# A change to a kernel

A Trainium2 kernel in raw Bass. Each change is traced through the code before it is run; then its result is given, and at the end why.

## The inputs

From the reference program:

~~~python
D_MODEL = 1024
BATCH = 1
SEQ = 256
DEPTH = 2
N_HEADS = 8
HEAD_DIM = 64
V_HEAD_DIM = 2 * HEAD_DIM
ATTN_QK_W = N_HEADS * 2 * HEAD_DIM
ATTN_V_W = N_HEADS * V_HEAD_DIM
Q_BLOCK = 128
CONV_W = 1024
CONV_K = 3
NUM_BUCKETS = 32
MAX_DISTANCE = 128
FF_DENSE = 2816
N_EXPERTS = 8
TOP_K = 2
FF_EXPERT = 3584
RMS_EPS = 1e-6
IN_W = 2 * ATTN_QK_W + ATTN_V_W + 3 * CONV_W + 2 * D_MODEL
N_DENSE_LAYERS = (DEPTH + 1) // 2
N_MOE_LAYERS = DEPTH // 2
kernel_name = "hybrid_diffattn_shortconv_moe_trunk"
_drawn_inputs = setup_inputs
def setup_inputs(seed: int = 0) -> dict:
    key = jax.random.key(seed)
    ks = jax.random.split(key, 17)
    f32 = jnp.float32
    nrm = lambda k, shape, s: (jax.random.normal(k, shape, f32) * s)
    x = jax.random.normal(ks[0], (BATCH, SEQ, D_MODEL), f32)
    rel_bias = nrm(ks[1], (NUM_BUCKETS, N_HEADS), 0.5)
    mix_norm_g = 1.0 + nrm(ks[2], (DEPTH, D_MODEL), 0.02)
    w_in = nrm(ks[3], (DEPTH, D_MODEL, IN_W), D_MODEL ** -0.5)
    lam_qk = nrm(ks[4], (DEPTH, 4, HEAD_DIM), 0.1)
    subln_g = 1.0 + nrm(ks[5], (DEPTH, V_HEAD_DIM), 0.02)
    conv_w = nrm(ks[6], (DEPTH, CONV_K, CONV_W), CONV_K ** -0.5)
    w_o_attn = nrm(ks[7], (DEPTH, ATTN_V_W, D_MODEL), ATTN_V_W ** -0.5)
    w_o_conv = nrm(ks[8], (DEPTH, CONV_W, D_MODEL), CONV_W ** -0.5)
    w_o = nrm(ks[9], (DEPTH, D_MODEL, D_MODEL), D_MODEL ** -0.5)
    ffn_norm_g = 1.0 + nrm(ks[10], (DEPTH, D_MODEL), 0.02)
    dense_w_gate_up = nrm(ks[11], (N_DENSE_LAYERS, D_MODEL, 2 * FF_DENSE), D_MODEL ** -0.5)
    dense_w_down = nrm(ks[12], (N_DENSE_LAYERS, FF_DENSE, D_MODEL), FF_DENSE ** -0.5)
    router_w = nrm(ks[13], (N_MOE_LAYERS, D_MODEL, N_EXPERTS), D_MODEL ** -0.5)
    expert_w_gate_up = nrm(ks[14], (N_MOE_LAYERS, N_EXPERTS, D_MODEL, 2 * FF_EXPERT), D_MODEL ** -0.5)
    expert_w_down = nrm(ks[15], (N_MOE_LAYERS, N_EXPERTS, FF_EXPERT, D_MODEL), FF_EXPERT ** -0.5)
    final_norm_g = 1.0 + nrm(ks[16], (D_MODEL,), 0.02)
    return {"x": x, "rel_bias": rel_bias, "mix_norm_g": mix_norm_g, "w_in": w_in,
            "lam_qk": lam_qk, "subln_g": subln_g, "conv_w": conv_w,
            "w_o_attn": w_o_attn, "w_o_conv": w_o_conv, "w_o": w_o,
            "ffn_norm_g": ffn_norm_g, "dense_w_gate_up": dense_w_gate_up,
            "dense_w_down": dense_w_down, "router_w": router_w,
            "expert_w_gate_up": expert_w_gate_up, "expert_w_down": expert_w_down,
            "final_norm_g": final_norm_g}
def setup_inputs(seed=0):
    import zlib
    import numpy as np
    out = dict(_drawn_inputs(seed))
    spreads = {}
    factors = {}
    for name, (base, spread) in spreads.items():
        noise = np.random.default_rng([zlib.crc32(name.encode()), seed]).standard_normal(out[name].shape)
        drawn = base * np.exp(spread * noise) if base else spread * noise
        out[name] = __import__('jax').numpy.asarray(drawn.astype(out[name].dtype))
    for name, factor in factors.items():
        out[name] = (out[name] * factor).astype(out[name].dtype)
    return out
~~~

## The kernel

This version passes the check below. Parts that the changes do not touch are left out, as marked.

~~~python
import math
from contextlib import ExitStack
import concourse.bass as bass
from concourse import mybir
P = 128
F32 = mybir.dt.float32
F32R = mybir.dt.float32r
I32 = mybir.dt.int32
ALU = mybir.AluOpType
ACT = mybir.ActivationFunctionType
AX = mybir.AxisListType.X
D = 1024
SEQ = 256
TT = SEQ // P
KC = D // P
HEADS = 8
# ... lines 17 to 19 left out
DEPTH = 2
FF = 2816
FE = 3584
EXPERTS = 8
CHUNK = 512
HALF = 2048
RAW = 6
SPLIT = 3
FFW = 256
FSTEPS = FF // FFW
MSTEPS = FE // CHUNK
SLOTS = 4
COLS = EXPERTS + SLOTS
WIDE = EXPERTS // 2
NARROW = P // 2
LINE = 384
# ... lines 36 to 38 left out
BLOCK_HALVES = 6 * MSTEPS
CYCLES = BLOCK_HALVES // RAW
MIX0 = (0, MIX_HALVES + DENSE_HALVES)
DENSE0 = MIX_HALVES
MOE0 = 2 * MIX_HALVES + DENSE_HALVES
# ... lines 44 to 73 left out
    uses, last, at, before_it = {b: 0 for b in (4, 5, 6, 7)}, {}, {}, {}
# ... lines 75 to 90 left out
def build(nc, x, rel_bias, mix_norm_g, lam_qk, subln_g, conv_w, ffn_norm_g, router_w, final_norm_g,
          mix_slabs, dense_slabs, expert_slabs, bucket_of, out):
    lines = nc.dram_tensor("bias_lines", (HEADS, P, LINE), F32, kind="Internal").ap()
    with ExitStack() as ctx:
        def sb(name, shape, dt=F32):
            return ctx.enter_context(nc.sbuf_tensor(name, shape, dt))
        def sem(name):
            return ctx.enter_context(nc.semaphore(name))
        w_raw = sb("w_raw", [P, RAW, HALF])
# ... lines 100 to 124 stand in the diff
        iota_1 = sb("iota_1", [P, P])
        zero_r = sb("zero_r", [P, CHUNK], F32R)
        relb = sb("relb", [64, HEADS])
# ... lines 128 to 151 left out
        first = sb("first", [P, TT, EXPERTS])
# ... lines 153 to 165 left out
        src = sb("src", [P, 6, 2 * EXPERTS])
        seats = sb("seats", [P, 2 * TT + 1, COLS])
        seat = sb("seat", [P, 2 * TT + 1])
        ctl = sb("ctl", [P, 1 + COLS])
        ctl_i = sb("ctl_i", [P, 1 + COLS], I32)
        gate = sb("gate", [P, 1])
        bank = [ctx.enter_context(nc.psum_tensor(f"bank{b}", [P, CHUNK], F32)) for b in range(8)]
# ... lines 173 to 175 left out
            return buf[:, :].rearrange("p (t d) -> p t d", t=TT)
        def tok_c(buf):
# ... lines 178 to 187 stand in the diff
        bucket = prob[0:NBUCKETS + 1, 0, :]
        lam_flat = k_buf[:, 0:DEPTH * 4 * HD]
        lamq = lam_flat.rearrange("p (l i d) -> p l i d", l=DEPTH, i=4)
# ... lines 191 to 195 left out
        xg_hi, xg_lo = hT_hi[:, 0:D], hT_lo[:, 0:D]
        hr_hi, hr_lo = tok_d(aT_hi), tok_d(aT_lo)
        ffT_two = ffT_hi.rearrange("p (j s) -> p j s", s=P)
        xg_two = xg_hi.rearrange("p (k s) -> p k s", s=P)
        xg_lo_k = xg_lo.rearrange("p (k s) -> p k s", s=P)
        gate_raw, up_raw = part[:, 0:CHUNK], part[:, CHUNK:2 * CHUNK]
        silu_T, prod_T = rows[:, 0:SEQ], rows[:, SEQ:2 * SEQ]
        upper, iota_x, fold = wgt[:, 0:P], wgt[:, P:2 * P], wgt[:, 2 * P:2 * P + NARROW]
# ... lines 204 to 216 stand in the diff
        conv_ps, conv_sb = sem("conv_ps"), sem("conv_sb")
        sum_ps = sem("sum_ps")
        line_ps, line_sb, relb_ready = sem("line_ps"), sem("line_sb"), sem("relb_ready")
        gsub_ready, scaled = sem("gsub_ready"), sem("scaled")
# ... lines 221 to 235 left out
        rtr_hi_ready, rtr_lo_ready, hr_hi_ready, hr_lo_ready = (
            sem("rtr_hi_ready"), sem("rtr_lo_ready"), sem("hr_hi_ready"), sem("hr_lo_ready"))
        logits_ps, gap_ready, gap_exp, mask_ready, place_ps = (
            sem("logits_ps"), sem("gap_ready"), sem("gap_exp"), sem("mask_ready"), sem("place_ps"))
# ... lines 240 to 242 left out
        e_silu, e_rows, e_turn, e_hi, e_lo = sem("e_silu"), sem("e_rows"), sem("e_turn"), sem("e_hi"), sem("e_lo")
        y_hi_ready, y_lo_ready, scatter_ps, x_add = sem("y_hi_ready"), sem("y_lo_ready"), sem("scatter_ps"), sem("x_add")
        pick_r_ready, pick_ready = sem("pick_r_ready"), sem("pick_ready")
        spread_ps, spread_ready = sem("spread_ps"), sem("spread_ready")
# ... lines 247 to 255 stand in the diff
            if n >= RAW and not slot_free:
                sp.wait_ge(lo_ready, n - RAW + 1 + RAW * cyc)
            sp.dma_start(w_raw[:, n % RAW, :], src).then_inc(landed[n % RAW], 16)
        def load_early(sp, n, src):
# ... lines 260 to 285 stand in the diff
                eng.wait_ge(act_rows, ACT_ROWS[layer, (kind, i)])
# ... lines 287 to 310 left out
        def job_in_bank(eng, layer, job, b):
            eng.wait_ge(bank_full[b], BANK_USES[b] * layer + BANK_AT[job, b])
# ... lines 313 to 322 left out
        def _(sp):
# ... lines 324 to 356 left out
            def stream_expert(e, b, opening=False):
                def gate_up(i, m):
                    return one(expert_slabs, BLOCK_HALVES * e + 6 * m + i)
# ... lines 360 to 366 left out
                for i in range(3):
                    load_half(sp, MOE0 + i, gate_up(i, 0), CYCLES * b)
                if opening:
                    job_in_bank(sp, 1, ("values", HEADS - 1), 7)
# ... lines 371 to 384 stand in the diff
                        load_half(sp, MOE0 + 14 + i, down_rows(i, 1))
                    with sp.Fori(3, MSTEPS) as m:
# ... lines 387 to 404 left out
        def _(pool):
# ... lines 406 to 419 left out
            def chain(ins):
                count[0] += 1
                ins.then_inc(pool_step, 1)
                pool.wait_ge(pool_step, count[0])
# ... lines 424 to 510 left out
            chain(pool.tensor_scalar(main, places[:, 0:2, :], 1.0, None, ALU.add))
            chain(pool.tensor_tensor(main, main, within[:, :, :], ALU.mult))
# ... lines 513 to 525 stand in the diff
            def bias_lines():
                for h in range(HEADS):
                    act.wait_ge(line_ps, h + 1)
                    act.activation(bias[:, h, :], bank[4 + h % 4][:, 0:LINE], ACT.Copy).then_inc(line_sb, 1)
# ... lines 530 to 677 left out
            def dense():
                def silu(m):
                    for t in range(TT):
                        act.wait_ge(d_rows, 2 * m + 1)
                        act.activation(tok_c(part)[:, t, 0:FFW], bank[t][:, 0:FFW], ACT.Silu).then_inc(d_silu, 1)
                def turn_hi(m):
                    act.wait_ge(d_turn, m + 1)
                    act.activation(ffT_hi, bank[2][:, :], ACT.Copy).then_inc(d_hi, 1)
# ... lines 686 to 690 left out
                with act.Fori(0, (FSTEPS - 1) // 2) as it:
                    for i in range(2):
# ... lines 693 to 698 left out
                        act.wait_ge(half_used, n + 2 + RAW * it)
                        silu(m)
                turn_hi(FSTEPS - 1)
            def experts():
# ... lines 703 to 714 stand in the diff
                    if two:
                        act.activation(xg_two[:, 0:4, lo:lo + NARROW], bank_quads(b)[:, :, lo:lo + NARROW],
                                       ACT.Copy).then_inc(xg_act, 1)
# ... lines 718 to 720 left out
                def take_y(b):
                    act.wait_ge(half_used, MOE0 + BLOCK_HALVES * b)
                    act.wait_ge(spread_ready, 2 * b)
                    for hf in range(2):
                        act.activation(y_hi[:, CHUNK * hf:CHUNK * (hf + 1)], bank[4 + hf][:, :], ACT.Copy,
                                       scale=gate[:, 0:1]).then_inc(y_hi_ready, 1)
                def silu(b, m):
                    act.wait_ge(e_rows, MSTEPS * b + m + 1)
                    act.activation(part[:, 0:CHUNK], bank[0][:, :], ACT.Silu).then_inc(e_silu, 1)
                def turn_hi(b, m):
                    act.wait_ge(e_turn, MSTEPS * b + m + 1)
                    act.activation(ffT_hi, bank[2][:, :], ACT.Copy).then_inc(e_hi, 1)
                def take_gate(b, m, at):
                    act.wait_ge(half_used, at)
                    act.wait_ge(e_rows, MSTEPS * b + m + 1)
                    act.activation(gate_raw, bank[0][:, :], ACT.Copy).then_inc(e_silu, 1)
                def take_up(at):
                    act.wait_ge(half_used, at)
                    act.activation(up_raw, bank[1][:, :], ACT.Copy).then_inc(e_rows, 1)
                def fold_silu(b, m):
                    act.wait_ge(e_turn, MSTEPS * b + m + 1)
                    act.activation(silu_T, bank[2][:, 0:SEQ], ACT.Silu).then_inc(f_silu, 1)
                def fold_hi(i2, m):
# ... lines 744 to 804 stand in the diff
                        gathered(b + 1, 2)
# ... lines 806 to 811 stand in the diff
                with act.Fori(0, 2) as i:
# ... lines 813 to 818 left out
                blocks = last + 1
# ... lines 820 to 825 left out
            act.dma_start(gain, mix_norm_g[1].partition_broadcast(P)).then_inc(gain_in, 16)
            dense()
            norm(2)
# ... lines 829 to 835 stand in the diff
                act.wait_ge(x_add, 4 * blocks + 2 * (t + 1))
                act.activation(part[:, :], X[:, t, :], ACT.Square, accum_out=ssq[:, t:t + 1]).then_inc(ss_ready, 1)
                act.wait_ge(ss_ready, 8 + t + 1)
        @block.vector
        def _(dve):
            count = [0]
            def chain(ins):
                count[0] += 1
                ins.then_inc(dve_step, 1)
                dve.wait_ge(dve_step, count[0])
# ... lines 846 to 1009 left out
                def turn_lo(m):
                    dve.wait_ge(d_hi, m + 1)
                    dve.tensor_tensor(ffT_lo, bank[2][:, :], ffT_hi, ALU.subtract).then_inc(d_lo, 1)
# ... lines 1013 to 1026 left out
            def route():
# ... lines 1028 to 1059 left out
                dve.scalar_tensor_tensor(out=seats[:, 0:TT, 0:1], in0=place[:, :, 0:1], scalar=1.0, in1=first[:, :, 0:1],
                                         op0=ALU.add, op1=ALU.mult).then_inc(seats_ready, 1)
                dve.wait_ge(seats_ready, 1)
# ... lines 1063 to 1068 stand in the diff
                chain(dve.tensor_tensor(top[:, 1, :], gap[:, :], top[:, 0, :], ALU.mult))
                chain(dve.tensor_tensor(picked[:, :, :, :], chosen[:, :, :, :],
                                        top[:, :, :].unsqueeze(3).to_broadcast(both), ALU.mult))
# ... lines 1072 to 1075 left out
                chain(dve.memset(seats[:, 2 * TT:2 * TT + 1, 0:1], 0.0))
                dve.tensor_tensor(fold[:, :], ident[:, 0:NARROW], ident[:, NARROW:P], ALU.add).then_inc(fold_ready, 1)
            def experts():
# ... lines 1079 to 1085 stand in the diff
                    dve.wait_ge(col_ready, g + 1)
                    dve.scalar_tensor_tensor(out=iota_x[:, :], in0=upper[:, :], scalar=seat[:, 2 * TT:2 * TT + 1],
                                             in1=iota_1[:, :], op0=ALU.mult, op1=ALU.add).then_inc(iota_ready, 1)
# ... lines 1089 to 1095 left out
                def gathered(g, i, two=False):
                    dve.wait_ge(gather_ps, 4 * g + i + 1)
                    b, lo = (7, 0) if i == 1 else (6, NARROW)
# ... lines 1099 to 1101 left out
                    else:
                        dve.tensor_copy((xg_hi if i == 1 else xg_lo)[:, CHUNK:D], bank[b][:, :]).then_inc(xg_dve, 1)
                def take_y(b):
                    for hf in range(2):
                        dve.wait_ge(y_hi_ready, 2 * b + hf + 1)
# ... lines 1107 to 1118 stand in the diff
                    dve.tensor_tensor(rows[:, 0:CHUNK], bank[1][:, :], part[:, 0:CHUNK], ALU.mult).then_inc(e_rows, 1)
                def turn_lo(b, m):
                    dve.wait_ge(e_hi, MSTEPS * b + m + 1)
                    dve.tensor_tensor(ffT_lo, bank[2][:, :], ffT_hi, ALU.subtract).then_inc(e_lo, 1)
                def fold_prod(b, i2, m):
                    dve.wait_ge(f_silu, MSTEPS * i2 + m + 1)
                    dve.tensor_tensor(prod_T, bank[2][:, SEQ:2 * SEQ], silu_T, ALU.mult).then_inc(f_prod, 1)
                def fold_lo(b, m):
# ... lines 1127 to 1161 stand in the diff
                    c = CYCLES * b
                    if closing:
                        dve.wait_ge(xg_act, 2 * b + 2)
# ... lines 1165 to 1183 stand in the diff
                        gathered(b + 1, 3)
# ... lines 1185 to 1190 stand in the diff
                with dve.Fori(0, 2) as i:
                    narrow_block(2 * i + 1, i)
                    wide_block(2 * i + 2, next_narrow=True)
                narrow_block(5, 2)
                with dve.Fori(6, last) as b:
                    wide_block(b)
# ... lines 1197 to 1203 stand in the diff
                    chain(dve.tensor_tensor(lamq[:, :, 2 * i, :], lamq[:, :, 2 * i, :], lamq[:, :, 2 * i + 1, :], ALU.mult))
                    chain(dve.tensor_reduce(lam4[:, i, :], lamq[:, :, 2 * i, :], AX, ALU.add))
# ... lines 1206 to 1229 left out
            dve.wait_ge(ss_ready, 2 * 4 + TT)
# ... lines 1231 to 1237 stand in the diff
            def bias_lines():
                n = DEPTH * 3 * KC
# ... lines 1240 to 1377 left out
                def gate_up(n, cyc):
                    for hf in range(2):
                        pe.wait_ge(lo_ready, n + hf + 1 + RAW * cyc)
                        for t in range(TT):
                            ins = tile_half(n, hf, t)
                        ins.then_inc(half_used, 1)
# ... lines 1384 to 1415 left out
            def experts():
# ... lines 1417 to 1436 left out
                def gather(g):
                    pe.wait_ge(pick_r_ready, 2 * g + 2)
                    for i, (src, k0, b) in enumerate(((hr_hi, 0, 6), (hr_hi, 4, 7), (hr_lo, 0, 3), (hr_lo, 4, 6))):
                        if i == 3:
                            pe.wait_ge(xg_act, 2 * g + 1)
                        for c in range(4):
                            for t in range(TT):
                                k = k0 + c
# ... lines 1445 to 1462 stand in the diff
                def turn(b, m):
                    pe.wait_ge(e_rows, MSTEPS * b + m + 2)
# ... lines 1465 to 1467 left out
                def fold_turn(b, m):
                    pe.wait_ge(e_silu, MSTEPS * b + m + 1)
                    pe.wait_ge(e_rows, MSTEPS * b + m + 2)
                    for i, raw in enumerate((gate_raw, up_raw)):
                        for j in range(4):
                            at = SEQ * i + NARROW * j
# ... lines 1474 to 1480 stand in the diff
                        for j in range(2):
                            whi, wlo = half_parts(n + i, 2, j)
                            at = slice(P * (2 * i + j), P * (2 * i + j) + P)
                            for hf in range(2):
# ... lines 1485 to 1494 stand in the diff
                    bk = (6, 7, 3, 6)[i]
                    if i == 3:
                        pe.wait_ge(x_add, 4 * b + 1)
                    cols = slice(CHUNK * hf, CHUNK * (hf + 1))
# ... lines 1499 to 1513 left out
                def block(b, two=False, opening=False, closing=False):
                    c = CYCLES * b
                    turned = fold_turn if two else turn
                    pe.wait_ge(xg_act, 2 * b + 2)
                    pe.wait_ge(xg_dve, 2 * b + 2)
                    if closing:
# ... lines 1520 to 1540 stand in the diff
                        down(MOE0 + 8, cm, b, m - 1, two)
                        turned(b, m)
                    if not closing:
# ... lines 1544 to 1635 left out
~~~

## The check

Each version is built for the chip and then run in the instruction-level simulator with its race detector on. The run must end, and the outputs must be finite and agree with the reference within bounds. A version can fail by a data race, a semaphore race, a deadlock, NaN or inf, wrong values, a read of memory that it has not written, or a refusal by the build. The simulator fills memory that was never written with NaN and refuses most reads of bytes that still belong to an earlier tile.

## Change 1, to the kernel above

~~~diff
--- before.py
+++ after.py
@@ -100,25 +100,30 @@
         w_hi = sb("w_hi", [P, SPLIT, HALF], F32R)
         w_lo = sb("w_lo", [P, SPLIT, HALF], F32R)
         X = sb("X", [P, TT, D])
-        hT_hi = sb("hT_hi", [P, KC * SEQ], F32R)
-        hT_lo = sb("hT_lo", [P, KC * SEQ], F32R)
-        q_buf = sb("q_buf", [P, KC * SEQ])
-        k_buf = sb("k_buf", [P, KC * SEQ])
-        v_buf = sb("v_buf", [P, KC * SEQ])
+        hT = sb("hT", [P, 2, KC * SEQ], F32R)
         aT_hi = sb("aT_hi", [P, KC * SEQ], F32R)
         aT_lo = sb("aT_lo", [P, KC * SEQ], F32R)
         cT_hi = sb("cT_hi", [P, KC * SEQ], F32R)
         cT_lo = sb("cT_lo", [P, KC * SEQ], F32R)
         rows = sb("rows", [P, TT * CHUNK])
         part = sb("part", [P, TT * CHUNK])
-        uT = sb("uT", [P, 4, SEQ + 2])
-        yT = sb("yT", [P, KC * P])
         prob = sb("prob", [P, 2, LINE])
         wgt = sb("wgt", [P, LINE])
         wgtT = sb("wgtT", [P, LINE])
         arow = sb("arow", [P, TT, P])
         squares = sb("squares", [P, TT, P])
-        bias = sb("bias", [P, HEADS, LINE])
+        with ExitStack() as trunk:
+            def shared(name, shape):
+                return trunk.enter_context(nc.sbuf_tensor(name, shape, F32))
+            q_buf = shared("q_buf", [P, KC * SEQ])
+            k_buf = shared("k_buf", [P, KC * SEQ])
+            v_buf = shared("v_buf", [P, KC * SEQ])
+            bias = shared("bias", [P, HEADS, LINE])
+            uT = shared("uT", [P, 4, SEQ + 2])
+            yT = shared("yT", [P, KC * P])
+        e_q, e_k, e_v, e_bias = (sb(name, [P, HALF], F32R) for name in ("e_q", "e_k", "e_v", "e_bias"))
+        last_gain = sb("last_gain", [P, D])
+        e_uy = sb("e_uy", [P, 2 * 4 * (SEQ + 2)], F32R)
         ident = sb("ident", [P, P])
         before = sb("before", [P, P])
         ones = sb("ones", [P, P])
@@ -178,10 +183,12 @@
             return buf[:, :].rearrange("p (t c) -> p t c", t=TT)
         def quad(ap):
             return ap.rearrange("p (c n) -> p c n", n=P)
+        hT_hi, hT_lo = hT[:, 0, :], hT[:, 1, :]
         hrow, merged = tok_d(q_buf), tok_d(k_buf)
         qT, kT = k_tok(q_buf), k_tok(k_buf)
         v_rows, sig_conv = tok_d(v_buf), tok_d(k_buf)
         sig_attn = (tok_c(part), tok_c(rows))
+        bias_flat = bias[:, :, :].rearrange("p h j -> p (h j)")
         gain = yT[:, :]
         yTv = yT[:, :].rearrange("p (c t) -> p c t", t=SEQ)
         relb_bc = v_buf[0:64, 0:HEADS * P].rearrange("b (h p) -> b h p", p=P)
@@ -204,13 +211,13 @@
         col_no = squares[:, :, :].rearrange("p t e -> p (t e)")[:, 0:COLS * 2 * EXPERTS].rearrange(
             "p (c e) -> p c e", c=COLS)
         wins, draws = beats[:, 0, :, :], ties[:, 0, :, :]
-        terms = q_buf[:, 0:6 * COLS * 2 * EXPERTS].rearrange("p (r c e) -> p r c e", r=6, c=COLS)
+        terms = wgtT[:, 0:2 * COLS * 2 * EXPERTS].rearrange("p (r c e) -> p r c e", r=2, c=COLS)
         x_in = [sem(f"x_in{t}") for t in range(TT)]
         relb_in, bucket_in, lam_in, sub_in, conv_in, rtr_in, gain_in = (
             sem(n) for n in ("relb_in", "bucket_in", "lam_in", "sub_in", "conv_in", "rtr_in", "gain_in"))
         line_out, bias_in, out_sent = sem("line_out"), sem("bias_in"), sem("out_sent")
         landed = [sem(f"landed{i}") for i in range(RAW)]
-        early_in = {MOE0 + i: sem(f"early_in{i}") for i in range(RAW // 2, RAW)}
+        early_in = {MOE0 + i: sem(f"early_in{i}") for i in (3, 4)}
         hi_ready, lo_ready, half_used = sem("hi_ready"), sem("lo_ready"), sem("half_used")
         bank_full = {b: sem(f"bank_full{b}") for b in (4, 5, 6, 7)}
         const_ready = sem("const_ready")
@@ -247,9 +254,19 @@
         gather_ps, xg_act, xg_dve, xg_both = sem("gather_ps"), sem("xg_act"), sem("xg_dve"), sem("xg_both")
         f_silu, f_prod = sem("f_silu"), sem("f_prod")
         col_ready, iota_ready, fold_ready = sem("col_ready"), sem("iota_ready"), sem("fold_ready")
-        early_raw = {MOE0 + RAW // 2: v_buf[:, :],
-                     MOE0 + RAW // 2 + 1: bias[:, :, :].rearrange("p h j -> p (h j)")[:, 0:HALF],
-                     MOE0 + RAW // 2 + 2: k_buf[:, :]}
+        early_raw = {MOE0 + 3: v_buf[:, :], MOE0 + 4: bias_flat[:, 0:HALF]}
+        moe_hi = {0: w_hi[:, 0, :], 1: w_hi[:, 1, :], 2: w_hi[:, 2, :], 3: e_k[:, :],
+                  4: hT[:, :, KC * P:2 * KC * P], 5: e_q[:, :]}
+        moe_lo = {0: w_lo[:, 0, :], 1: w_lo[:, 1, :], 2: w_lo[:, 2, :], 3: e_uy[:, 0:HALF],
+                  4: e_v[:, :], 5: e_bias[:, :]}
+        def hi_slot(n):
+            return moe_hi[n % RAW] if n >= MOE0 else w_hi[:, n % SPLIT, :]
+        def lo_slot(n):
+            return moe_lo[n % RAW] if n >= MOE0 else w_lo[:, n % SPLIT, :]
+        def in_pair(ap):
+            return ap.rearrange("p (h c) -> p h c", h=2)
+        def raw_of(n, early):
+            return early_raw[n] if early else w_raw[:, n % RAW, :]
         def one(slabs, at):
             return slabs[bass.ds(at, 1), :, :].rearrange("o p c -> (o p) c")
         def load_half(sp, n, src, cyc=0, slot_free=False):
@@ -260,26 +277,50 @@
             sp.wait_ge(lo_ready, n - RAW + 1)
             sp.sem_inc(landed[n % RAW], 16)
             sp.dma_start(early_raw[n], src).then_inc(early_in[n], 16)
-        def split_hi(act, n, cyc=0, early=False):
+        def hi_slot_free(act, n, cyc, opening):
+            if n < MOE0 or opening and n < MOE0 + 2:
+                if n >= SPLIT:
+                    act.wait_ge(half_used, n - SPLIT + 1 + RAW * cyc)
+            elif opening and n == MOE0 + 2:
+                job_in_bank(act, DEPTH - 1, ("turn_m", 1), 7)
+            elif opening and n == MOE0 + 3:
+                act.wait_ge(logits_ps, TT)
+            elif opening and n == MOE0 + 4:
+                act.wait_ge(hr_lo_ready, TT)
+            else:
+                act.wait_ge(half_used, n - RAW + 1 + RAW * cyc)
+        def split_hi(act, n, cyc=0, opening=False):
+            early = opening and n in early_raw
             act.wait_ge(landed[n % RAW], 16 * (n // RAW + 1) + 16 * cyc)
             if early:
                 act.wait_ge(early_in[n], 16)
-            if n >= SPLIT:
-                act.wait_ge(half_used, n - SPLIT + 1 + RAW * cyc)
-            act.activation(w_hi[:, n % SPLIT, :], early_raw[n] if early else w_raw[:, n % RAW, :],
-                           ACT.Copy).then_inc(hi_ready, 1)
-        def split_lo(eng, n, cyc=0, early=False):
+            hi_slot_free(act, n, cyc, opening)
+            if n >= MOE0 and n % RAW == 4:
+                act.activation(hi_slot(n), in_pair(raw_of(n, early)),
+                               ACT.Copy).then_inc(hi_ready, 1)
+            else:
+                act.activation(hi_slot(n), raw_of(n, early), ACT.Copy).then_inc(hi_ready, 1)
+        def split_lo(eng, n, cyc=0, opening=False):
+            early = opening and n in early_raw
             eng.wait_ge(hi_ready, n + 1 + RAW * cyc)
-            eng.tensor_tensor(w_lo[:, n % SPLIT, :], early_raw[n] if early else w_raw[:, n % RAW, :], w_hi[:, n % SPLIT, :],
-                              ALU.subtract).then_inc(lo_ready, 1)
+            if n >= MOE0 and n % RAW == 4:
+                eng.tensor_tensor(in_pair(lo_slot(n)), in_pair(raw_of(n, early)), hi_slot(n),
+                                  ALU.subtract).then_inc(lo_ready, 1)
+            else:
+                eng.tensor_tensor(lo_slot(n), raw_of(n, early), hi_slot(n), ALU.subtract).then_inc(lo_ready, 1)
         def product(pe, dst, hi, lo, whi, wlo, first, last):
             pe.matmul(dst, hi, whi, start=first, stop=False, skip_group_check=True)
             pe.matmul(dst, hi, wlo, start=False, stop=False, skip_group_check=True)
             return pe.matmul(dst, lo, whi, start=False, stop=last, skip_group_check=True)
         def half_parts(n, rows_, c):
-            a = w_hi[:, n % SPLIT, :].rearrange("p (k c) -> p k c", k=rows_)[:, c]
-            b = w_lo[:, n % SPLIT, :].rearrange("p (k c) -> p k c", k=rows_)[:, c]
-            return a, b
+            hi, lo = hi_slot(n), lo_slot(n)
+            if n < MOE0 or n % RAW != 4:
+                hi_part = hi.rearrange("p (k c) -> p k c", k=rows_)[:, c]
+            elif rows_ == 2:
+                hi_part = hi[:, c, :]
+            else:
+                hi_part = hi[:, c // 2, CHUNK * (c % 2):CHUNK * (c % 2) + CHUNK]
+            return hi_part, lo.rearrange("p (k c) -> p k c", k=rows_)[:, c]
         def unit_out(eng, layer, u):
             kind, i = UNIT[u]
             if kind in ("q", "k", "cb"):
@@ -371,14 +412,12 @@
                     load_early(sp, MOE0 + 3, gate_up(3, 0))
                     sp.wait_ge(biased, DEPTH * HEADS)
                     load_early(sp, MOE0 + 4, gate_up(0, 1))
-                    job_in_bank(sp, 1, ("turn_m", 1), 7)
-                    load_early(sp, MOE0 + 5, gate_up(1, 1))
-                    for i in range(2, 4):
+                    for i in range(1, 4):
                         load_half(sp, MOE0 + 4 + i, gate_up(i, 1))
                     load_half(sp, MOE0 + 8, down_rows(0, 0))
                     load_half(sp, MOE0 + 9, down_rows(1, 0), slot_free=True)
-                    for i in range(2):
-                        load_half(sp, MOE0 + 10 + i, gate_up(i, 2), slot_free=True)
+                    load_half(sp, MOE0 + 10, gate_up(0, 2), slot_free=True)
+                    load_half(sp, MOE0 + 11, gate_up(1, 2))
                     for i in range(2, 4):
                         load_half(sp, MOE0 + 10 + i, gate_up(i, 2))
                     for i in range(2):
@@ -513,13 +552,17 @@
             chain(pool.tensor_tensor(within[:, :, :], mask[:, :, :], within[:, :, :], ALU.subtract))
             chain(pool.tensor_scalar(rest, rest, 1.0, None, ALU.add))
             chain(pool.tensor_tensor(rest, rest, within[:, :, :], ALU.mult))
-            for c in range(COLS):
-                chain(pool.tensor_tensor(terms[:, :, c, :], src[:, :, :],
-                                         col_no[:, c:c + 1, :].to_broadcast([P, 6, 2 * EXPERTS]), ALU.mult))
-            for n in (8, 4, 2, 1):
-                chain(pool.tensor_tensor(terms[:, :, :, 0:n], terms[:, :, :, 0:n], terms[:, :, :, n:2 * n], ALU.add))
-            chain(pool.tensor_copy(seats[:, :, 1:COLS], terms[:, 1:6, 1:COLS, 0]))
-            chain(pool.tensor_copy(ctl[:, 1:1 + COLS], terms[:, 0, :, 0]))
+            for r in (0, 2, 4):
+                for c in range(COLS):
+                    chain(pool.tensor_tensor(terms[:, :, c, :], src[:, r:r + 2, :],
+                                             col_no[:, c:c + 1, :].to_broadcast([P, 2, 2 * EXPERTS]), ALU.mult))
+                for n in (8, 4, 2, 1):
+                    chain(pool.tensor_tensor(terms[:, :, :, 0:n], terms[:, :, :, 0:n], terms[:, :, :, n:2 * n], ALU.add))
+                if r:
+                    chain(pool.tensor_copy(seats[:, r - 1:r + 1, 1:COLS], terms[:, :, 1:COLS, 0]))
+                else:
+                    chain(pool.tensor_copy(ctl[:, 1:1 + COLS], terms[:, 0, :, 0]))
+                    chain(pool.tensor_copy(seats[:, 0:1, 1:COLS], terms[:, 1:2, 1:COLS, 0]))
             pool.tensor_copy(ctl_i[:, :], ctl[:, :]).then_inc(route_ready, 1)
         @block.scalar
         def _(act):
@@ -703,12 +746,13 @@
                 act.wait_ge(hrow_ready, 8)
                 for t in range(TT):
                     act.activation(hr_hi[:, t, :], hrow[:, t, :], ACT.Copy).then_inc(hr_hi_ready, 1)
-                split_hi(act, MOE0 + 2)
+                split_hi(act, MOE0 + 2, opening=True)
                 act.wait_ge(gap_ready, 1)
                 act.activation(gap[:, :], gap[:, :], ACT.Exp).then_inc(gap_exp, 1)
                 act.wait_ge(seats_ready, 1)
                 act.activation(places[:, :, :].rearrange("p a e -> p (a e)"), bank[5][:, 0:3 * EXPERTS],
                                ACT.Copy).then_inc(places_out, 1)
+                split_hi(act, MOE0 + 3, opening=True)
                 def gathered(g, i, two=False):
                     act.wait_ge(gather_ps, 4 * g + i + 1)
                     b, lo = (6, 0) if i == 0 else (3, NARROW)
@@ -744,61 +788,84 @@
                     act.wait_ge(f_prod, MSTEPS * i2 + m + 1)
                     act.activation(ffT_two[:, :, 0:NARROW], prod_T.rearrange("p (j s) -> p j s", s=NARROW),
                                    ACT.Copy).then_inc(e_hi, 1)
-                def begin(b, opening=False):
+                def begin(b):
                     c = CYCLES * b
-                    if not opening:
-                        split_hi(act, MOE0, c)
-                        split_hi(act, MOE0 + 1, c)
-                        take_y(b)
-                        split_hi(act, MOE0 + 2, c)
+                    split_hi(act, MOE0 + 4, c)
+                    take_y(b)
+                    split_hi(act, MOE0 + 5, c)
                 def spread_out(b):
                     act.wait_ge(spread_ps, b + 1)
                     act.activation(spread_r, bank[7][:, 0:SEQ].rearrange("p (t j) -> p t j", t=TT),
                                    ACT.Copy).then_inc(spread_ready, 1)
                     act.activation(gate[:, :], bank[7][:, SEQ:SEQ + 1], ACT.Copy).then_inc(spread_ready, 1)
+                def wide_silu(b, m):
+                    act.wait_ge(half_used, MOE0 + 2 + RAW * (CYCLES * b + m))
+                    silu(b, m)
                 def wide_block(b, opening=False, next_narrow=False):
                     c = CYCLES * b
-                    begin(b, opening)
-                    for i in range(3, 6):
-                        split_hi(act, MOE0 + i, c, early=opening)
+                    if not opening:
+                        begin(b)
+                    for i in (6, 7, 8):
+                        split_hi(act, MOE0 + i, c)
                     act.wait_ge(half_used, MOE0 + 4 + BLOCK_HALVES * b)
                     silu(b, 0)
-                    spread_out(b)
-                    with act.Fori(1, MSTEPS) as m:
-                        cm = c + m - 1
-                        split_hi(act, MOE0 + 6, cm)
-                        turn_hi(b, m - 1)
-                        for i in range(7, 11):
+                    split_hi(act, MOE0 + 9, c)
+                    turn_hi(b, 0)
+                    def step(m, m1=False):
+                        cm = c + m
+                        for i in (4, 5, 6):
                             split_hi(act, MOE0 + i, cm)
-                        act.wait_ge(half_used, MOE0 + 8 + RAW * cm)
-                        silu(b, m)
-                        split_hi(act, MOE0 + 11, cm)
-                    turn_hi(b, MSTEPS - 1)
+                        wide_silu(b, m)
+                        for i in (7, 8):
+                            split_hi(act, MOE0 + i, cm)
+                        if m1:
+                            spread_out(b)
+                        split_hi(act, MOE0 + 9, cm)
+                        turn_hi(b, m)
+                    step(1, m1=True)
+                    with act.Fori(2, MSTEPS) as m:
+                        step(m)
                     for i in (0, 2):
                         gathered(b + 1, i, next_narrow)
                 def narrow_block(b, i2, closing=False):
                     c = CYCLES * b
                     begin(b)
-                    split_hi(act, MOE0 + 3, c)
-                    split_hi(act, MOE0 + 4, c)
+                    split_hi(act, MOE0 + 6, c)
+                    split_hi(act, MOE0 + 7, c)
                     take_gate(b, 0, MOE0 + 2 + BLOCK_HALVES * b)
+                    split_hi(act, MOE0 + 8, c)
                     take_up(MOE0 + 4 + BLOCK_HALVES * b)
-                    split_hi(act, MOE0 + 5, c)
-                    spread_out(b)
-                    with act.Fori(1, MSTEPS) as m:
-                        cm = c + m - 1
-                        split_hi(act, MOE0 + 6, cm)
-                        fold_silu(b, m - 1)
-                        split_hi(act, MOE0 + 7, cm)
-                        fold_hi(i2, m - 1)
-                        split_hi(act, MOE0 + 8, cm)
-                        take_gate(b, m, MOE0 + 6 + RAW * cm)
-                        split_hi(act, MOE0 + 9, cm)
-                        take_up(MOE0 + 8 + RAW * cm)
-                        split_hi(act, MOE0 + 10, cm)
-                        split_hi(act, MOE0 + 11, cm)
-                    fold_silu(b, MSTEPS - 1)
-                    if not closing:
+                    split_hi(act, MOE0 + 9, c)
+                    def step(m, m1=False, ahead=True):
+                        cm = c + m
+                        split_hi(act, MOE0 + 4, cm)
+                        if m1:
+                            fold_silu(b, 0)
+                        else:
+                            fold_hi(i2, m - 1)
+                        split_hi(act, MOE0 + 5, cm)
+                        if m1:
+                            fold_hi(i2, 0)
+                        take_gate(b, m, MOE0 + RAW * cm)
+                        if ahead:
+                            split_hi(act, MOE0 + 6, cm)
+                        take_up(MOE0 + 2 + RAW * cm)
+                        if ahead:
+                            split_hi(act, MOE0 + 7, cm)
+                            split_hi(act, MOE0 + 8, cm)
+                        if m1:
+                            spread_out(b)
+                        if ahead:
+                            split_hi(act, MOE0 + 9, cm)
+                        fold_silu(b, m)
+                    step(1, m1=True)
+                    if closing:
+                        with act.Fori(2, MSTEPS - 1) as m:
+                            step(m)
+                        step(MSTEPS - 1, ahead=False)
+                    else:
+                        with act.Fori(2, MSTEPS) as m:
+                            step(m)
                         gathered(b + 1, 0)
                     fold_hi(i2, MSTEPS - 1)
                     if not closing:
@@ -806,6 +873,8 @@
                 act.wait_ge(moe_init, 1)
                 for i in (0, 2):
                     gathered(0, i)
+                for i in (4, 5):
+                    split_hi(act, MOE0 + i, opening=True)
                 wide_block(0, opening=True, next_narrow=True)
                 act.wait_ge(route_ready, 1)
                 last = act.value_load(ctl_i[0:1, 0:1], min_val=EXPERTS - 1, max_val=EXPERTS - 1 + SLOTS)
@@ -829,7 +898,7 @@
             mixer(1)
             norm(3)
             act.wait_ge(hrow_ready, 8)
-            act.dma_start(gain, final_norm_g.partition_broadcast(P)).then_inc(gain_in, 16)
+            act.dma_start(last_gain[:, :], final_norm_g.partition_broadcast(P)).then_inc(gain_in, 16)
             blocks = experts()
             act.wait_ge(e_rows, MSTEPS * EXPERTS)
             for t in range(TT):
@@ -1063,6 +1132,7 @@
                 for t in range(TT):
                     dve.tensor_scalar(pick_r[:, t, :], iota_1[:, :], seats[:, t, 0:1], None,
                                       ALU.is_equal).then_inc(pick_r_ready, 1)
+                split_lo(dve, MOE0 + 3, opening=True)
                 dve.wait_ge(gap_exp, 1)
                 chain(dve.tensor_scalar(top[:, 1, :], gap[:, :], 1.0, None, ALU.add))
                 chain(dve.reciprocal(top[:, 0, :], top[:, 1, :]))
@@ -1079,7 +1149,7 @@
                 for sm, n in ((e_rows, 1), (e_lo, 1), (y_hi_ready, 2), (scatter_ps, 4), (x_add, 4)):
                     dve.sem_inc(sm, n)
                 dve.sem_inc(moe_init, 1)
-                split_lo(dve, MOE0 + 2)
+                split_lo(dve, MOE0 + 2, opening=True)
                 route()
                 def make_pick(g, rest_only=False):
                     dve.tensor_copy(seat[:, :], seats[:, :, bass.ds(g, 1)].rearrange("p c o -> p (c o)")).then_inc(col_ready, 1)
@@ -1107,12 +1177,11 @@
                         dve.scalar_tensor_tensor(out=y_lo[:, CHUNK * hf:CHUNK * (hf + 1)], in0=bank[4 + hf][:, :],
                                                  scalar=gate[:, 0:1], in1=y_hi[:, CHUNK * hf:CHUNK * (hf + 1)],
                                                  op0=ALU.mult, op1=ALU.subtract).then_inc(y_lo_ready, 1)
-                def add_scattered(b):
-                    for i, bk in enumerate((6, 7, 3, 6)):
-                        t, hf = i // 2, i % 2
-                        dve.wait_ge(scatter_ps, 4 * b + i + 1)
-                        dve.tensor_tensor(X[:, t, CHUNK * hf:CHUNK * (hf + 1)], X[:, t, CHUNK * hf:CHUNK * (hf + 1)],
-                                          bank[bk][:, :], ALU.add).then_inc(x_add, 1)
+                def add_scattered(b, i):
+                    t, hf = i // 2, i % 2
+                    dve.wait_ge(scatter_ps, 4 * b + i + 1)
+                    dve.tensor_tensor(X[:, t, CHUNK * hf:CHUNK * (hf + 1)], X[:, t, CHUNK * hf:CHUNK * (hf + 1)],
+                                      bank[(6, 7, 3, 6)[i]][:, :], ALU.add).then_inc(x_add, 1)
                 def gated(b, m):
                     dve.wait_ge(e_silu, MSTEPS * b + m + 1)
                     dve.wait_ge(e_lo, MSTEPS * b + m + 1)
@@ -1127,35 +1196,44 @@
                     dve.wait_ge(e_hi, MSTEPS * b + m + 1)
                     dve.tensor_tensor(ffT_two[:, :, NARROW:P], prod_T.rearrange("p (j s) -> p j s", s=NARROW),
                                       ffT_two[:, :, 0:NARROW], ALU.subtract).then_inc(e_lo, 1)
-                def begin(b, opening=False):
+                def begin(b):
                     c = CYCLES * b
-                    if not opening:
-                        split_lo(dve, MOE0, c)
-                        split_lo(dve, MOE0 + 1, c)
-                        take_y(b)
-                        split_lo(dve, MOE0 + 2, c)
-                    for i in range(3, 6):
-                        split_lo(dve, MOE0 + i, c, early=opening)
+                    split_lo(dve, MOE0 + 4, c)
+                    take_y(b)
+                    split_lo(dve, MOE0 + 5, c)
                 def next_pick(b):
                     dve.wait_ge(route_ready, 1)
                     dve.wait_ge(spread_ps, b + 1)
                     make_pick(b + 1)
                 def wide_block(b, opening=False, next_narrow=False):
                     c = CYCLES * b
-                    begin(b, opening)
+                    if not opening:
+                        begin(b)
+                    for i in (6, 7, 8):
+                        split_lo(dve, MOE0 + i, c)
                     gated(b, 0)
-                    if not opening:
-                        add_scattered(b)
-                    next_pick(b)
-                    with dve.Fori(1, MSTEPS) as m:
-                        cm = c + m - 1
+                    split_lo(dve, MOE0 + 9, c)
+                    turn_lo(b, 0)
+                    def step(m, m1=False):
+                        cm = c + m
+                        split_lo(dve, MOE0 + 4, cm)
+                        split_lo(dve, MOE0 + 5, cm)
+                        if m1 and not opening:
+                            for i in range(3):
+                                add_scattered(b, i)
                         split_lo(dve, MOE0 + 6, cm)
-                        turn_lo(b, m - 1)
-                        for i in range(7, 11):
-                            split_lo(dve, MOE0 + i, cm)
                         gated(b, m)
-                        split_lo(dve, MOE0 + 11, cm)
-                    turn_lo(b, MSTEPS - 1)
+                        split_lo(dve, MOE0 + 7, cm)
+                        if m1 and not opening:
+                            add_scattered(b, 3)
+                        split_lo(dve, MOE0 + 8, cm)
+                        if m1:
+                            next_pick(b)
+                        split_lo(dve, MOE0 + 9, cm)
+                        turn_lo(b, m)
+                    step(1, m1=True)
+                    with dve.Fori(2, MSTEPS) as m:
+                        step(m)
                     for i in (1, 3):
                         gathered(b + 1, i, next_narrow)
                 def narrow_block(b, i2, closing=False):
@@ -1165,19 +1243,40 @@
                         dve.wait_ge(xg_dve, 2 * b + 2)
                         dve.tensor_copy(xg_two[:, :, NARROW:P], xg_lo_k[:, :, NARROW:P]).then_inc(xg_both, 1)
                     begin(b)
-                    add_scattered(b)
-                    if not closing:
-                        next_pick(b)
-                    with dve.Fori(1, MSTEPS) as m:
-                        cm = c + m - 1
-                        split_lo(dve, MOE0 + 6, cm)
-                        fold_prod(b, i2, m - 1)
-                        split_lo(dve, MOE0 + 7, cm)
-                        fold_lo(b, m - 1)
-                        for i in range(8, 12):
-                            split_lo(dve, MOE0 + i, cm)
-                    fold_prod(b, i2, MSTEPS - 1)
-                    if not closing:
+                    for i in (6, 7, 8, 9):
+                        split_lo(dve, MOE0 + i, c)
+                    def step(m, m1=False, ahead=True):
+                        cm = c + m
+                        split_lo(dve, MOE0 + 4, cm)
+                        if m1:
+                            fold_prod(b, i2, 0)
+                        else:
+                            fold_lo(b, m - 1)
+                        split_lo(dve, MOE0 + 5, cm)
+                        if m1:
+                            fold_lo(b, 0)
+                            for i in range(3):
+                                add_scattered(b, i)
+                        if ahead:
+                            for i in (6, 7):
+                                split_lo(dve, MOE0 + i, cm)
+                        if m1:
+                            add_scattered(b, 3)
+                        if ahead:
+                            split_lo(dve, MOE0 + 8, cm)
+                        if m1 and not closing:
+                            next_pick(b)
+                        if ahead:
+                            split_lo(dve, MOE0 + 9, cm)
+                        fold_prod(b, i2, m)
+                    step(1, m1=True)
+                    if closing:
+                        with dve.Fori(2, MSTEPS - 1) as m:
+                            step(m)
+                        step(MSTEPS - 1, ahead=False)
+                    else:
+                        with dve.Fori(2, MSTEPS) as m:
+                            step(m)
                         gathered(b + 1, 1)
                     fold_lo(b, MSTEPS - 1)
                     if not closing:
@@ -1185,6 +1284,8 @@
                 make_pick(0, rest_only=True)
                 for i in (1, 3):
                     gathered(0, i)
+                for i in (4, 5):
+                    split_lo(dve, MOE0 + i, opening=True)
                 wide_block(0, opening=True, next_narrow=True)
                 dve.wait_ge(route_ready, 1)
                 last = dve.value_load(ctl_i[0:1, 0:1], min_val=EXPERTS - 1, max_val=EXPERTS - 1 + SLOTS)
@@ -1197,7 +1298,8 @@
                 narrow_block(last, 3, closing=True)
                 blocks = last + 1
                 take_y(blocks)
-                add_scattered(blocks)
+                for i in range(4):
+                    add_scattered(blocks, i)
             def constants():
                 dve.wait_ge(lam_in, 16)
                 for i in range(2):
@@ -1231,7 +1333,7 @@
             y = rsqrt_of(ssq[:, 0:TT], 1.0 / D, slice(0, TT))
             dve.wait_ge(gain_in, 16 * 5)
             for t in range(TT):
-                dve.scalar_tensor_tensor(out=hrow[:, t, :], in0=X[:, t, :], scalar=y[:, t:t + 1], in1=gain,
+                dve.scalar_tensor_tensor(out=hrow[:, t, :], in0=X[:, t, :], scalar=y[:, t:t + 1], in1=last_gain[:, :],
                                          op0=ALU.mult, op1=ALU.mult).then_inc(hrow_ready, 1)
         @block.tensor
         def _(pe):
@@ -1445,18 +1547,20 @@
                                 ins = pe.matmul(bank[b][:, P * c:P * c + P], src[:, t, P * k:P * k + P], pick_r[:, t, :],
                                                 start=t == 0, stop=t == TT - 1)
                         ins.then_inc(gather_ps, 1)
+                def up_half(n, cyc, b, hf, two=False):
+                    pe.wait_ge(lo_ready, n + hf + 1 + RAW * cyc)
+                    for c in range(4):
+                        k = 4 * hf + c
+                        whi, wlo = half_parts(n + hf, 4, c)
+                        at = slice(P * k, P * k + P)
+                        if two:
+                            ins = both_parts(bank[b][:, :], xg_two[:, k, :], whi, wlo, k == 0, k == KC - 1)
+                        else:
+                            ins = product(pe, bank[b][:, :], xg_hi[:, at], xg_lo[:, at], whi, wlo, k == 0, k == KC - 1)
+                    ins.then_inc(half_used, 1)
                 def up(n, cyc, b, two=False):
                     for hf in range(2):
-                        pe.wait_ge(lo_ready, n + hf + 1 + RAW * cyc)
-                        for c in range(4):
-                            k = 4 * hf + c
-                            whi, wlo = half_parts(n + hf, 4, c)
-                            at = slice(P * k, P * k + P)
-                            if two:
-                                ins = both_parts(bank[b][:, :], xg_two[:, k, :], whi, wlo, k == 0, k == KC - 1)
-                            else:
-                                ins = product(pe, bank[b][:, :], xg_hi[:, at], xg_lo[:, at], whi, wlo, k == 0, k == KC - 1)
-                        ins.then_inc(half_used, 1)
+                        up_half(n, cyc, b, hf, two)
                 def both_parts(dst, x, whi, wlo, first, last):
                     pe.matmul(dst, x, whi, start=first, stop=False, skip_group_check=True)
                     return pe.matmul(dst, x, wlo, start=False, stop=last, skip_group_check=True)
@@ -1474,7 +1578,7 @@
                             ins = pe.matmul(bank[2][:, at:at + NARROW], raw[:, P * j:P * j + P], fold[:, :],
                                             start=True, stop=True, skip_group_check=True)
                     ins.then_inc(e_turn, 1)
-                def down(n, cyc, b, m, two=False):
+                def down(n, cyc, b, m, two=False, first=False):
                     pe.wait_ge(e_lo, MSTEPS * b + m + 2)
                     for i in range(2):
                         pe.wait_ge(lo_ready, n + i + 1 + RAW * cyc)
@@ -1485,10 +1589,10 @@
                                 cols = slice(CHUNK * hf, CHUNK * (hf + 1))
                                 if two:
                                     ins = both_parts(bank[4 + hf][:, :], ffT_hi[:, at], whi[:, cols], wlo[:, cols],
-                                                     False, False)
+                                                     first and i + j == 0, False)
                                 else:
                                     ins = product(pe, bank[4 + hf][:, :], ffT_hi[:, at], ffT_lo[:, at],
-                                                  whi[:, cols], wlo[:, cols], False, False)
+                                                  whi[:, cols], wlo[:, cols], first and i + j == 0, False)
                         ins.then_inc(half_used, 1)
                 def scatter(b, i):
                     t, hf = i // 2, i % 2
@@ -1520,21 +1624,23 @@
                         pe.wait_ge(xg_both, 1)
                     up(MOE0, c, 0, two)
                     up(MOE0 + 2, c, 1, two)
+                    pe.wait_ge(e_silu, MSTEPS * b + 1)
+                    up_half(MOE0 + 4, c, 0, 0, two)
+                    turned(b, 0)
+                    up_half(MOE0 + 4, c, 0, 1, two)
                     if opening:
                         pe.wait_ge(places_out, 1)
                     else:
                         pe.wait_ge(y_lo_ready, 2 * b)
-                    for hf in range(2):
-                        pe.matmul(bank[4 + hf][:, :], zero_r[:, 0:P], zero_r[:, :], start=True, stop=False,
-                                  skip_group_check=True)
-                    if not opening:
                         for i in range(3):
                             scatter(b, i)
-                    turned(b, 0)
+                    up(MOE0 + 6, c, 1, two)
                     if not opening:
                         scatter(b, 3)
                     spread(b, opening)
-                    with pe.Fori(1, MSTEPS) as m:
+                    down(MOE0 + 8, c, b, 0, two, first=True)
+                    turned(b, 1)
+                    with pe.Fori(2, MSTEPS) as m:
                         cm = c + m - 1
                         up(MOE0 + 4, cm, 0, two)
                         up(MOE0 + 6, cm, 1, two)
~~~

### Trace

1. The hunks in order.
- Allocation: `hT_hi`/`hT_lo` become one `hT`. `q_buf`, `k_buf`, `v_buf`, `bias`, `uT`, `yT` are closed early, then `e_q`, `e_k`, `e_v`, `e_bias`, `last_gain`, `e_uy` are allocated.
- Views: `bias_flat`, and `terms` moved to `wgtT`. `early_in` has two entries.
- Slots: `moe_hi`/`moe_lo`, `hi_slot_free`, `split_hi`/`split_lo` with `opening`, `half_parts`.
- SP: early load of `MOE0 + 5` dropped; `MOE0 + 11` loses `slot_free`.
- Pool: the routing sum runs in three passes.
- ACT and DVE: block order rewritten, `add_scattered(b, i)`, `last_gain`.
- PE: `up_half`, `down(first=...)`, zero matmuls to banks 4 and 5 removed.

2. Sizes. Old group: 3 x 8192 + 12288 + 4128 + 4096 = 45088 bytes. New group: 4 x 8192 + 4096 + 8256 = 45120. The new tensors reuse the freed range, growth is 32 bytes, and `ident` is allocated after both. `e_bias` plus `last_gain` is exactly `bias`; `e_uy[:, 0:HALF]` lies on `uT` and part of `yT`. No space fault.

3. Phase of the slots. `w_in` has 8192 columns, 32 halves; the three output matrices have 12 more, so 44 per mixer. Dense has 11 x 3 = 33. MOE0 = 88 + 33 = 121, so MOE0 % 6 = 1 and MOE0 % 3 = 1. Then MOE0 and +1 use `w_hi` 1 and 2, +2 uses `e_k`, +3 `hT`, +4 `e_q`, +5 `w_hi` 0. The special waits fit: `turn_m` for `k_buf`, `logits_ps` for `hT`, `hr_lo_ready` for `hrow` in `q_buf`. For +5 the else branch waits `half_used` 121, so half 120, the last reader of slot 0, is finished.

4. Does a split overwrite its own raw data? Half +3 has raw `v_buf` and lo `e_v`, the same bytes; +4 has `bias` and `e_bias`. Each `split_lo` is in place with identical patterns, and `hi_ready` orders ACT's read first. `in_pair` gives [128, 2, 1024], matching `hT[:, :, 1024:2048]`, which misses `xg_hi` and `xg_lo` in the first 1024 columns. `half_parts` with c = 3 takes row 1, columns 512 to 1023, which is right. This closes.

5. `terms`: 2 x 12 x 16 = 384 = `LINE`. Pass r=0 gives `ctl` and seats row 0; r=2 rows 1 and 2; r=4 rows 3 and 4. These are the old `terms[:, 1:6]` rows, and each step is chained.

6. PSUM start. With the zero matmuls gone, `down(..., first=True)` gives `start` at i=j=0 for hf 0 and hf 1, each in its own bank. The Trainium skill's PSUM page says such a first matmul clears its bank's bits and overwrites; the later matmuls accumulate. Banks 4 and 5 are protected by the earlier `pe.wait_ge(y_lo_ready, 2 * b)`.

7. Counts in a block. A block has 42 halves. `step(6)` ends with +9 at cm=c+6, offset 45, so halves 0 to 3 of the next block are prepared, and `begin` continues at its +4 and +5. Closing stops at 41. In step 1, ACT split 10 waits for half 4, split 11 for half 5, split 12 for half 6; PE reaches all of them before needing these splits. DVE adds quarter 0 after split 11, and PE's `scatter(b, 3)` follows `up(MOE0 + 6)`, whose operands were split earlier. No printed cycle.

8. Bank 0 reuse. `up_half(MOE0 + 4, c, 0, 0)` follows `e_silu >= 7*b + 1`, after ACT's last read of bank 0 for m=0; DVE's product reads bank 1. The later `up(MOE0 + 6)` into bank 1 follows `turned(b, 0)`, whose `e_rows` wait covers that read.

9. Early loads and SP. `slot_free` on +9 and +10 matches raw slots whose +3 and +4 data went elsewhere; +11 waits `lo_ready` MOE0+6, after +5's raw was consumed. `last_gain` lands after `hrow_ready` 8, past the attention use of `bias`; it avoids the `e_bias` bytes.

10. Which wait does the first `MOE0` split take? The printed `experts()` starts with `split_hi(act, MOE0 + 2, opening=True)`; neither it nor `wide_block(0, opening=True, ...)` splits MOE0 or MOE0+1 for the opening. PE's `up(MOE0, c, 0, two)` needs them, so calls in left-out lines make them. The hunk offsets leave no unshown edit there, and the old signature had no `opening`. Those calls therefore run with the default False.

11. `hi_slot_free(act, 121, 0, False)`: `n < MOE0` is false, `opening and n < MOE0 + 2` is false, all three `elif` tests are false, and the else branch waits `half_used >= 121 - 6 + 1 = 116`. The old line waited `121 - 3 + 1 = 119`. The slot is `w_hi[:, 1, :]`, whose previous tenant is half 118, since 118 % 3 = 1. PE is finished with it only at count 119. For half 122 the wait is 117 instead of 120, with slot 2 held by half 119.

12. Does anything else order ACT's write behind PE? ACT's split of half 120 waits 118, which proves only half 117 used. `landed` and SP's `lo_ready` wait concern raw slots, filled when a half is split, not when it is multiplied. `split_lo` waits only `hi_ready`, so DVE's write to `w_lo` slot 1 inherits the same gap. Only a position after the norm's reading of finished X would close it. That position is in lines left out. The old arrangement, with +2 held back until after `hrow_ready`, fits +0 and +1 being prefetched while the last mixer halves are multiplied.

13. Weighing. Slot aliases, accumulation start, block counts and routing sums hold. The `opening and n < MOE0 + 2` branch is not reached by any printed call, and the wait taken is three counts short: PE reading half 118 or 119 against ACT overwriting `w_hi` slot 1 or 2. The race detector is expected to report this first; the residual doubt is the unseen position of those two splits.

Verdict before the run: it fails with a data race (chance of passing: 30 in 100).

### Result

The version failed with a data race.

~~~text
RaceCondition: Single-core race (core 0)
WRITE(w_hi) without proper synchronization with prior op READ(w_hi) which is PE instruction #3304, but this WRITE is only synchronized with PE instructions through #3289.
Prior Instruction I-8635 :  PE Matmult out=[dt.float32@bank3_set:[[512, 128], [1, 512]]] in=[dt.float32r@w_hi_set+2048:[[6144, 128], [1, 512]], dt.float32r@hT_set+2176:[[4096, 128], [1, 128]]] start_tensor_calc=False stop_tensor_calc=False tile_size=(128, 128) tile_position=(0, 0) 
Current Instruction I-2334 : ACT Activation wait:S[half_used]>=116 out=[dt.float32r@w_hi_set+2048:[[6144, 128], [1, 2048]]] in=[dt.float32@w_raw_set+2048:[[12288, 128], [1, 2048]], 0, 1, 0] func=ActivationFunctionType.Copy  update:S[hi_ready]++1
~~~

## Trying a fix

Step 11 found it: ACT's wait `half_used` >= 116 is half 121 in the else branch, writing `w_hi` offset 2048 while PE #3304 still reads; only #3289 is covered. Halves 121 and 122 must wait for 119 and 120 without relying on `opening`.

~~~diff
--- before.py
+++ after.py
@@ -279,5 +279,5 @@
             sp.dma_start(early_raw[n], src).then_inc(early_in[n], 16)
         def hi_slot_free(act, n, cyc, opening):
-            if n < MOE0 or opening and n < MOE0 + 2:
+            if n < MOE0 + 2:
                 if n >= SPLIT:
                     act.wait_ge(half_used, n - SPLIT + 1 + RAW * cyc)
~~~

Every printed block call splits `MOE0 + 4` or later, so the literals `MOE0` and `MOE0 + 1` likely belong only to the opening prefetch. They now wait for 119 and 120, the counts of the old formula, and `w_lo` follows through `hi_ready`. Later halves keep their waits. No count or space changes. The remaining risk is a hidden race on the shared bytes, such as `e_uy` or `wgtT`, whose earlier users are partly left out. Chance of passing: 77 in 100.

The patched version passed the check.

The run confirms that the opening splits of halves 121 and 122 can wait by the old distance; the patched version was not run on a chip. It cures the fault and gives up no part of the change: among printed calls no half below `MOE0 + 2` is split, and from there on the waits are unchanged. That the literals `MOE0` and `MOE0 + 1` serve only the opening is a guess at left-out lines. Passing `opening=True` in those unseen calls would likely do too.

## Why change 1 failed

The wait before a slot's write must cover the last use of the slot's previous tenant. Across the boundary into `moe_hi` the tenant of `w_hi` slots 1 and 2 is three halves back, not six. Before the change `n - SPLIT + 1` guarded both slots.

The Trainium skill's overview says that engines are ordered only by semaphores and that unsynchronised access to one memory is a real hazard. A chip could use half 121's weights in matmuls meant for half 118.

The trace in hindsight. The trace's forecast of a data race was right, and step 11 decided it.

Step 6 is false for the opening block: "Banks 4 and 5 are protected by the earlier `pe.wait_ge(y_lo_ready, 2 * b)`". That wait stands in the else branch; with `opening` the code waits `places_out` >= 1.

Steps 10 and 12 rested on left-out lines: that unseen calls split halves 121 and 122 with the default flag, and where they stand. The failing run bears this out for half 121. Half 122, waiting 117 instead of 120, likely had the same fault; the report does not name it, and the patch mends both. The other doubts, on aliases, counts and `terms`, raised no fault in the simulator run of the patched version.

To carry over. When the length of a buffer ring or its mapping of items to slots changes at a boundary, compute for each first tenant of a reused slot which item last held those bytes and compare it with the wait that is taken. When a new keyword selects that wait, find every call that keeps the default.
